# A change to a kernel

A Trainium2 kernel in Tile. Each change is traced through the code before it is run; then its result is given, and at the end why.

## The reference

~~~python
import math
import jax, jax.numpy as jnp
from jax import lax
import numpy as np
D_MODEL = 1024
BATCH = 1
SEQ = 1024
DEPTH = 1
PLE_DIM = 256
MIX_WIDTH = D_MODEL
POOL_WIDTH = MIX_WIDTH // 2
POOL_WINDOWS = (2, 4, 8, 16)
N_POOL_GROUPS = len(POOL_WINDOWS)
POOL_GROUP = POOL_WIDTH // N_POOL_GROUPS
HEAD_DIM = 64
ATTN_WIDTH = MIX_WIDTH - POOL_WIDTH
N_Q_HEADS = ATTN_WIDTH // HEAD_DIM
N_KV_HEADS = 2
GQA_GROUP = N_Q_HEADS // N_KV_HEADS
KV_WIDTH = N_KV_HEADS * HEAD_DIM
IN_WIDTH = POOL_WIDTH + ATTN_WIDTH + 2 * KV_WIDTH
WINDOW = 128
BLOCK = 128
D_FF = 4 * D_MODEL
LN_EPS = 1e-5
DEEPNORM_ALPHA = (2 * DEPTH) ** 0.25
DEEPNORM_BETA = (8 * DEPTH) ** -0.25
NEG_INF = -1e30
kernel_name = "hymba_pool_swa_deepnorm_layer"
def layer_norm(x, g, b):
    xf = x.astype(jnp.float32)
    mu = jnp.mean(xf, axis=-1, keepdims=True)
    xc = xf - mu
    var = jnp.mean(xc * xc, axis=-1, keepdims=True)
    y = xc * lax.rsqrt(var + LN_EPS) * g.astype(jnp.float32) + b.astype(jnp.float32)
    return y.astype(x.dtype)
def alibi_slopes(n_heads):
    h = jnp.arange(1, n_heads + 1, dtype=jnp.float32)
    return jnp.exp2(-8.0 * h / n_heads)
def pool_mixer(u, w_pool, pool_scale):
    B, S, _ = u.shape
    uf = u.astype(jnp.float32)
    cs = jnp.pad(jnp.cumsum(uf, axis=1), ((0, 0), (1, 0), (0, 0)))
    t = jnp.arange(S)
    outs = []
    for g, w in enumerate(POOL_WINDOWS):
        sl = slice(g * POOL_GROUP, (g + 1) * POOL_GROUP)
        c = cs[..., sl]
        lo = jnp.maximum(t + 1 - w, 0)
        win_sum = c[:, 1:] - c[:, lo]
        count = (t + 1 - lo).astype(jnp.float32)[None, :, None]
        outs.append(win_sum / count - uf[..., sl])
    d = jnp.stack(outs, axis=2).astype(u.dtype)
    y = jnp.einsum('bsgc,gcd->bsgd', d, w_pool).reshape(B, S, POOL_WIDTH)
    return y * pool_scale
def sliding_window_attention(q, k, v, sinks):
    B, S = q.shape[:2]
    nb = S // BLOCK
    qb = q.reshape(B, nb, BLOCK, N_KV_HEADS, GQA_GROUP, HEAD_DIM)
    def band(a):
        ab = a.reshape(B, nb, BLOCK, N_KV_HEADS, HEAD_DIM)
        prev = jnp.pad(ab, ((0, 0), (1, 0), (0, 0), (0, 0), (0, 0)))[:, :-1]
        return jnp.concatenate([prev, ab], axis=2)
    kb, vb = band(k), band(v)
    scale = 1.0 / math.sqrt(HEAD_DIM)
    scores = jnp.einsum('bnqkgd,bnjkd->bnkgqj', qb, kb).astype(jnp.float32) * scale
    qi = jnp.arange(BLOCK)
    kj = jnp.arange(2 * BLOCK)
    dist = (qi[:, None] + BLOCK - kj[None, :])
    in_band = (dist >= 0) & (dist < WINDOW)
    key_pos = jnp.arange(nb)[:, None] * BLOCK - BLOCK + kj[None, :]
    mask = in_band[None] & (key_pos >= 0)[:, None, :]
    slopes = alibi_slopes(N_Q_HEADS).reshape(N_KV_HEADS, GQA_GROUP)
    bias = -slopes[:, :, None, None] * dist.astype(jnp.float32)[None, None]
    scores = jnp.where(mask[None, :, None, None], scores + bias[None, None], NEG_INF)
    sink = sinks.astype(jnp.float32).reshape(1, 1, N_KV_HEADS, GQA_GROUP, 1, 1)
    m = jnp.maximum(jnp.max(scores, axis=-1, keepdims=True), sink)
    e = jnp.exp(scores - m)
    denom = jnp.sum(e, axis=-1, keepdims=True) + jnp.exp(sink - m)
    probs = (e / denom).astype(v.dtype)
    out = jnp.einsum('bnkgqj,bnjkd->bnqkgd', probs, vb)
    return out.reshape(B, S, ATTN_WIDTH)
def setup_inputs(seed: int = 0) -> dict:
    key = jax.random.key(seed)
    ks = jax.random.split(key, 16)
    f32 = jnp.float32
    def nrm(k, shape, std):
        return jax.random.normal(k, shape, f32) * std
    return {
        "x": nrm(ks[0], (BATCH, SEQ, D_MODEL), 1.0),
        "p": nrm(ks[1], (DEPTH, BATCH, SEQ, PLE_DIM), 1.0),
        "w_in": nrm(ks[2], (DEPTH, D_MODEL, IN_WIDTH), D_MODEL ** -0.5),
        "w_pool": nrm(ks[3], (DEPTH, N_POOL_GROUPS, POOL_GROUP, POOL_GROUP), POOL_GROUP ** -0.5),
        "pool_scale": 1.0 + nrm(ks[4], (DEPTH, POOL_WIDTH), 0.1),
        "attn_sinks": nrm(ks[5], (DEPTH, N_Q_HEADS), 0.5),
        "w_out": nrm(ks[6], (DEPTH, MIX_WIDTH, D_MODEL), MIX_WIDTH ** -0.5 * DEEPNORM_BETA),
        "ln1_g": 1.0 + nrm(ks[7], (DEPTH, D_MODEL), 0.05),
        "ln1_b": nrm(ks[8], (DEPTH, D_MODEL), 0.02),
        "w_ff1": nrm(ks[9], (DEPTH, D_MODEL, D_FF), D_MODEL ** -0.5),
        "w_ff2": nrm(ks[10], (DEPTH, D_FF, D_MODEL), D_FF ** -0.5 * DEEPNORM_BETA),
        "ln2_g": 1.0 + nrm(ks[11], (DEPTH, D_MODEL), 0.05),
        "ln2_b": nrm(ks[12], (DEPTH, D_MODEL), 0.02),
        "w_ple": nrm(ks[13], (DEPTH, PLE_DIM, D_MODEL), PLE_DIM ** -0.5),
        "w_ple_gate": nrm(ks[14], (DEPTH, D_MODEL, D_MODEL), D_MODEL ** -0.5),
        "b_ple_gate": nrm(ks[15], (DEPTH, D_MODEL), 0.02),
    }
def reference(x, p, w_in, w_pool, pool_scale, attn_sinks, w_out, ln1_g, ln1_b,
              w_ff1, w_ff2, ln2_g, ln2_b, w_ple, w_ple_gate, b_ple_gate):
    B, S, _ = x.shape
    h = x
    for i in range(DEPTH):
        z = h @ w_in[i]
        u_pool = z[..., :POOL_WIDTH]
        q = z[..., POOL_WIDTH:POOL_WIDTH + ATTN_WIDTH].reshape(B, S, N_Q_HEADS, HEAD_DIM)
        k = z[..., POOL_WIDTH + ATTN_WIDTH:POOL_WIDTH + ATTN_WIDTH + KV_WIDTH].reshape(B, S, N_KV_HEADS, HEAD_DIM)
        v = z[..., POOL_WIDTH + ATTN_WIDTH + KV_WIDTH:].reshape(B, S, N_KV_HEADS, HEAD_DIM)
        y_pool = pool_mixer(u_pool, w_pool[i], pool_scale[i])
        y_attn = sliding_window_attention(q, k, v, attn_sinks[i])
        mix = jnp.concatenate([y_pool, y_attn], axis=-1) @ w_out[i]
        h = layer_norm(DEEPNORM_ALPHA * h + mix, ln1_g[i], ln1_b[i])
        ff = jnp.square(jax.nn.relu(h @ w_ff1[i])) @ w_ff2[i]
        h = layer_norm(DEEPNORM_ALPHA * h + ff, ln2_g[i], ln2_b[i])
        gate = jax.nn.sigmoid(h @ w_ple_gate[i] + b_ple_gate[i])
        h = h + gate * (p[i] @ w_ple[i])
    return h
_drawn_inputs = setup_inputs
def setup_inputs(seed=0):
    import zlib
    import numpy as np
    out = dict(_drawn_inputs(seed))
    spreads = {}
    factors = {'attn_sinks': 8.0, 'ln1_b': 3.163, 'ln2_b': 3.22, 'b_ple_gate': 8.0}
    for name, (base, spread) in spreads.items():
        noise = np.random.default_rng([zlib.crc32(name.encode()), seed]).standard_normal(out[name].shape)
        drawn = base * np.exp(spread * noise) if base else spread * noise
        out[name] = __import__('jax').numpy.asarray(drawn.astype(out[name].dtype))
    for name, factor in factors.items():
        out[name] = (out[name] * factor).astype(out[name].dtype)
    return out
~~~

## The kernel

This version passes the check below.

~~~python
import concourse.bass as bass
import concourse.tile as tile
from concourse import mybir
from concourse.masks import make_identity
from concourse._compat import with_exitstack
from contextlib import ExitStack
F32 = mybir.dt.float32
F32R = mybir.dt.float32r
AF = mybir.ActivationFunctionType
ALU = mybir.AluOpType
P = 128
D = 1024
S = 1024
HALF = 512
NT = S // P
NK = D // P
DFF = 4096
NPAIR = DFF // P // 2
NQUAD = NPAIR // 2
NH = 8
HD = 64
LN_EPS = 1e-5
ALPHA = 2.0 ** 0.25
WINDOWS = (2, 4, 8, 16)
PAD = 16
SLOPES = [2.0 ** -(h + 1) for h in range(NH)]
FIRST = ((3, 0, 1), (0, 0, 2), (1, 0, 2), (2, 0, 2), (3, 1, 2), (0, 2, 4), (1, 2, 4), (3, 2, 4), (2, 2, 4), (0, 4, 8), (3, 4, 6), (1, 4, 8), (2, 4, 8), (3, 6, 8))
PRODUCTS = {
    1: (((0, 0, 1), (1, 1, 1)), ((0, 0, 1), (1, 1, 1)), ((0, 0, 1), (1, 1, 1))),
    2: (((1, 0, 1), (1, 1, 1)), ((0, 0, 1),), ((1, 0, 1), (1, 1, -1))),
    3: (((0, 0, 1),), ((0, 1, 1), (1, 1, -1)), ((0, 1, 1),)),
    4: (((1, 1, 1),), ((1, 0, 1), (0, 0, -1)), ((1, 0, 1),)),
    5: (((0, 0, 1), (0, 1, 1)), ((1, 1, 1),), ((0, 0, -1), (0, 1, 1))),
    6: (((1, 0, 1), (0, 0, -1)), ((0, 0, 1), (0, 1, 1)), ((1, 1, 1),)),
    7: (((0, 1, 1), (1, 1, -1)), ((1, 0, 1), (1, 1, 1)), ((0, 0, 1),)),
}
SEQUENCE = (1, 5, 4, 3, 7, 6, 2)
MERGE = {7: 4, 6: 3}
QORDER = (6, 7, 0, 1, 2, 3, 4, 5)
NKEEP = 2
STEPS = {
    "a11": ("11", "A", False),
    "s2": ("T2", "B", False),
    "s3": ("T3", "Y", False),
    "s1": ("T1", "Z", False),
    "a12": ("21", "A", True),
    "s4": ("22", "Z", True),
    "a22": ("T4", "Y", True),
}
BLOCK = {"a11": 0, "a12": 1, "a21": 2, "a22": 3}
NPRE = 8
PLAIN = 4
HALVES = (slice(0, HALF), slice(HALF, D))
NLAST = NPAIR - 4
AHEAD = 4
@with_exitstack
def layer(ctx, tc, xT, x, pT, w_in, w_pool, pscale, sinks, w_out, ln1, w1, w2, ln2, w_ple, w_gate, bgate, bias, rcount, out):
    nc = tc.nc
    PSUM = bass.MemoryType.PSUM
    cp = ctx.enter_context(tc.tile_pool(name="cp", bufs=1))
    sb = ctx.enter_context(tc.tile_pool(name="sb", bufs=1))
    uid = [0]
    def nm(s):
        uid[0] += 1
        return f"{s}_{uid[0]}"
    def big(shape, dt=F32R):
        return sb.tile(shape, dt, tag="c", bufs=6, name=nm("c"))
    def wt(shape, dt=F32R):
        return sb.tile(shape, dt, tag="w", bufs=2, name=nm("w"))
    def nat(shape, dt=F32):
        return sb.tile(shape, dt, tag="n", bufs=8, name=nm("n"))
    def stage(shape):
        return sb.tile(shape, F32, tag="st", bufs=2, name=nm("st"))
    def small(shape):
        return cp.tile(shape, F32, tag="sm", bufs=10, name=nm("sm"))
    def high(dst, src, scale=None):
        if scale is None:
            nc.scalar.copy(out=dst, in_=src)
        else:
            nc.scalar.mul(out=dst, in_=src, mul=scale)
    def low(eng, dst, src, hi):
        return eng.tensor_tensor(out=dst, in0=src, in1=hi.bitcast(F32), op=ALU.subtract)
    def load_split(dst_h, dst_l, src, shape, eng, st=None, queue=None):
        st = stage(shape) if st is None else st
        load = (queue or nc.sync).dma_start(out=st, in_=src)
        high(dst_h, st)
        low(eng, dst_l, st, dst_h)
        return load
    def mm3(o, ah, al, bh, bl, first, last, more=False):
        nc.tensor.matmul(o, ah, bh, start=first, stop=False, skip_group_check=more)
        nc.tensor.matmul(o, ah, bl, start=False, stop=False, skip_group_check=more)
        nc.tensor.matmul(o, al, bh, start=False, stop=last, skip_group_check=more)
    def add(o, a, b, op=ALU.add):
        nc.vector.tensor_tensor(out=o, in0=a, in1=b, op=op)
    ident = cp.tile([P, P], F32, name="ident")
    make_identity(nc, ident)
    mhalf = cp.tile([P, 1], F32, name="mhalf")
    nc.vector.memset(mhalf, -0.5)
    small([P, 16])
    cp.tile([P, 56], F32, name="pad0")
    nat([P, D])
    stage([P, D])
    wt([P, 2, NK, P])
    h_dram = [tc.dram_tile([P, D], F32, name=f"hd{n}") for n in range(NT)]
    t_dram = [tc.dram_tile([P, 4, 2 * P], F32, name=f"td{n}") for n in range(2 * NT)]
    s_dram = [tc.dram_tile([P, 2, HALF], F32, name=f"sd{q}") for q in range(NQUAD - NKEEP)]
    g_dram = {t: [tc.dram_tile([P, 2, HALF], F32, name=f"g{t}{i}") for i in range(2)] for t in ("T1", "T2", "T3", "T4")}
    f_dram = [tc.dram_tile([P, 2, 2, 2, HALF], F32, name=f"fd{q}") for q in range(NQUAD - NKEEP)]
    pa_ctx = ExitStack()
    pa = pa_ctx.enter_context(tc.tile_pool(name="pa", bufs=1))
    ps_ctx = ExitStack()
    ps = ps_ctx.enter_context(tc.tile_pool(name="ps", bufs=1, space=PSUM))
    def keep(shape, dt=F32R):
        return pa.tile(shape, dt, tag="k", bufs=3, name=nm("k"))
    def tmp(shape, dt=F32):
        return pa.tile(shape, dt, tag="tmp", bufs=1, name=nm("tmp"))
    def row(shape, dt=F32):
        return pa.tile(shape, dt, tag="h", bufs=6, name=nm("h"))
    wp = pa.tile([P, 2, 4, P], F32R, name="wp")
    tmp([P, 2, HALF])
    row([P, PAD + HALF])
    halo = pa.tile([P, 4, PAD], F32, name="halo")
    sink_sb = pa.tile([P, NH], F32, name="sink_sb")
    psc = pa.tile([P, 4], F32, name="psc")
    rc = pa.tile([P, PAD], F32, name="rc")
    nd = pa.tile([P, 2 * P], F32, name="nd")
    pa.tile([P, HALF], F32, tag="yl", bufs=1, name=nm("yl"))
    pa.tile([P, 64], F32, name="pad")
    keep([P, 2, 2, HALF])
    pa.tile([P, 2, 4, P], F32R, tag="pp", bufs=2, name=nm("pp"))
    def acc_ps():
        return ps.tile([P, HALF], F32, tag="mm", bufs=3, name=nm("mm"))
    def tr_ps():
        return ps.tile([P, 4, P], F32, tag="pt", bufs=2, name=nm("pt"))
    xs = [[big([P, 2, 4, HALF]) for _ in range(2)] for _ in range(2)]
    def load_x(t):
        for kp in range(4):
            d = xs[t][kp // 2][:, :, (kp % 2) * 2 : (kp % 2) * 2 + 2, :]
            load_split(d[:, 0], d[:, 1], xT[t, kp], None, nc.vector, nat([P, 2, HALF]))
    def z_mm(o, w, t, k):
        xk = xs[t][k // 4]
        mm3(o, w[:, 0, k, :], w[:, 1, k, :], xk[:, 0, k % 4, :], xk[:, 1, k % 4, :], k == 0, k == NK - 1)
    loads = []
    def z_tile(c, t, home=None):
        w = (home or wt)([P, 2, NK, P])
        loads.append(load_split(w[:, 0], w[:, 1], w_in[c], [P, NK, P], nc.vector))
        o = acc_ps()
        for k in range(NK):
            z_mm(o, w, t, k)
        return o
    def z_first():
        w = [wt([P, 2, NK, P]) for _ in range(2)] + [big([P, 2, NK, P])]
        raw = [stage([P, NK, P]) for _ in range(2)]
        xr = [nat([P, 2, HALF]) for _ in range(4)]
        raw.append(nat([P, NK, P]))
        def w_part(c, a, b):
            load_split(w[c][:, 0, a:b], w[c][:, 1, a:b], w_in[c, :, a:b], None, nc.vector, raw[c][:, a:b], nc.scalar if a == 0 else None)
        def x_part(a, b):
            d = xs[0][a // 4][:, :, a % 4 : a % 4 + b - a, :]
            load_split(d[:, 0], d[:, 1], xT[0, a // 2, :, a % 2 : a % 2 + b - a, :], None, nc.vector, xr[a // 2][:, a % 2 : a % 2 + b - a])
        for c, a, b in FIRST:
            if c < 3:
                w_part(c, a, b)
            else:
                x_part(a, b)
        os = [acc_ps() for _ in range(3)]
        for k in range(NK - 2):
            for c in range(3):
                z_mm(os[c], w[c], 0, k)
        for c in range(3):
            for k in range(NK - 2, NK):
                z_mm(os[c], w[c], 0, k)
        return os
    KH = [None] * 2
    def keys(t, o):
        KH[t] = keep([P, 2, 2, HALF])
        for g in range(2):
            r = slice(g * HD, (g + 1) * HD)
            high(KH[t][0:HD, 0, g, :], o[r, :])
            high(KH[t][HD:P, 0, g, :], o[r, :])
            low(nc.vector, KH[t][0:HD, 1, g, :], o[r, :], KH[t][0:HD, 0, g, :])
            low(nc.vector, KH[t][HD:P, 1, g, :], o[r, :], KH[t][HD:P, 0, g, :])
    VV = [None]
    def values(t, o):
        if t == 0:
            VV[0] = keep([P, NT, 2, 2, HD])
        vt = row([P, HALF])
        copied = nc.scalar.copy(out=vt, in_=o)
        pv = tr_ps()
        for b in range(4):
            nc.tensor.transpose(pv[:, b, :], vt[:, b * P : (b + 1) * P], ident)
        v4 = pv.rearrange("p b (g d) -> p b g d", g=2)
        dst = VV[0][:, 4 * t : 4 * t + 4]
        for g in range(2):
            high(dst[:, :, g, 0, :], v4[:, :, g, :])
            low(nc.vector, dst[:, :, g, 1, :], v4[:, :, g, :], dst[:, :, g, 0, :])
        return copied
    QQ = [[None] * 4 for _ in range(2)]
    def queries(t, half):
        for j in (2 * half, 2 * half + 1):
            o = first[2] if t == j == 0 else z_tile(2 + j, t, big if t == 0 and j == 1 else None)
            q = nat([P, 2, HALF], F32R)
            QQ[t][j] = q
            for i in range(2):
                r = slice(i * HD, (i + 1) * HD)
                sc = HD ** -0.5 / SLOPES[2 * j + i]
                high(q[0:HD, i, :], o[r, :], sc)
                nc.vector.scalar_tensor_tensor(
                    out=q[HD:P, i, :], in0=o[r, :], scalar=sc, in1=q[0:HD, i, :].bitcast(F32),
                    op0=ALU.mult, op1=ALU.subtract,
                )
    mixA = [None] * 2
    def attention(n):
        t, c = n // 4, (n % 4) * P
        yt = pa.tile([P, 4, P], F32, tag="y", bufs=2, name=nm("y"))
        lo = 0 if n else 1
        k0 = lo * P
        for g in range(2):
            e = pa.tile([P, 4, 2 * P + 1], F32, tag="e", bufs=2, name=nm("e"))
            st = small([P, 16])
            for j in range(2):
                s = ps.tile([P, 2, 2 * P], F32, tag="s", bufs=2, name=nm("s"))
                for i in range(2):
                    ql = QQ[t][2 * g + j][:, i, c : c + P]
                    if n % 4:
                        parts = [(slice(0, 2 * P), KH[t], c - P, 2 * P)]
                    elif n:
                        parts = [(slice(0, P), KH[t - 1], HALF - P, P), (slice(P, 2 * P), KH[t], c, P)]
                    else:
                        parts = [(slice(P, 2 * P), KH[t], c, P)]
                    for dst, kt, kk, kn in parts:
                        nc.tensor.matmul(s[:, i, dst], ql, kt[:, 0, g, kk : kk + kn], start=True, stop=False)
                        nc.tensor.matmul(s[:, i, dst], ql, kt[:, 1, g, kk : kk + kn], start=False, stop=True)
                for i in range(2):
                    h = 4 * g + 2 * j + i
                    nc.vector.tensor_tensor_reduce(
                        out=e[:, 2 * j + i, k0 : 2 * P], in0=s[:, i, k0 : 2 * P], in1=nd[:, k0 : 2 * P],
                        scale=-SLOPES[h], scalar=sink_sb[:, h : h + 1], op0=ALU.add, op1=ALU.min,
                        accum_out=st[:, 2 * j + i : 2 * j + i + 1],
                    )
            nc.gpsimd.tensor_copy(out=e[:, :, 2 * P], in_=sink_sb[:, 4 * g : 4 * g + 4])
            for i in range(4):
                nc.scalar.activation(
                    out=e[:, i, k0 : 2 * P + 1], in_=e[:, i, k0 : 2 * P + 1], func=AF.Exp,
                    bias=st[:, i : i + 1], scale=-1.0, accum_out=st[:, 8 + i : 9 + i],
                )
            nc.vector.reciprocal(out=st[:, 12:16], in_=st[:, 8:12])
            for i in range(4):
                nc.vector.tensor_scalar(
                    out=e[:, i, k0 : 2 * P], in0=e[:, i, k0 : 2 * P], scalar1=st[:, 12 + i : 13 + i], scalar2=None, op0=ALU.mult
                )
            av = ps.tile([P, HALF], F32, tag="av", bufs=1, name=nm("av"))
            for kb in range(lo, 2):
                pt = tr_ps()
                for i in range(4):
                    nc.tensor.transpose(pt[:, i, :], e[:, i, kb * P : (kb + 1) * P], ident)
                pp = pa.tile([P, 2, 4, P], F32R, tag="pp", bufs=2, name=nm("pp"))
                high(pp[:, 0], pt)
                low(nc.vector, pp[:, 1], pt, pp[:, 0])
                blk = n - 1 + kb
                nc.tensor.matmul(av, VV[0][:, blk, g], pp[:, 0], start=(kb == lo), stop=False)
                nc.tensor.matmul(av, VV[0][:, blk, g], pp[:, 1], start=False, stop=(kb == 1))
            yl = pa.tile([P, HALF], F32, tag="yl", bufs=1, name=nm("yl"))
            nc.scalar.copy(out=yl[0:HD], in_=av[HD:P, :])
            nc.vector.tensor_tensor(
                out=yt[g * HD : (g + 1) * HD].rearrange("p a b -> p (a b)"), in0=av[0:HD, :], in1=yl[0:HD], op=ALU.add
            )
        if n % 4 == 0:
            mixA[t] = big([P, 2, 4, HALF])
        m = mixA[t]
        high(m[:, 0, :, c : c + P], yt)
        low(nc.gpsimd, m[:, 1, :, c : c + P], yt, m[:, 0, :, c : c + P])
    mixP = [None] * 2
    nc.gpsimd.memset(halo, 0.0)
    steps = [(gi, t) for t in range(2) for gi in (3, 2, 1, 0)]
    ahead = []
    def pooling(n):
        for _ in range(n):
            while steps and len(ahead) < 2:
                gi, t = steps.pop(0)
                ahead.append((gi, t, z_tile(6 + gi, t)))
            pool_group(*ahead.pop(0))
    def pool_group(gi, t, o):
        win = WINDOWS[gi]
        u = row([P, PAD + HALF])
        nc.gpsimd.tensor_copy(out=u[:, 0:PAD], in_=halo[:, gi, :])
        nc.scalar.copy(out=u[:, PAD:], in_=o)
        if t == 0:
            nc.gpsimd.tensor_copy(out=halo[:, gi, :], in_=u[:, HALF : HALF + PAD])
        sums = [row([P, PAD + HALF]) for _ in range(2)]
        cur, a, side = 1, u, 0
        while cur < win:
            d0 = 2 * cur - 1
            b = sums[side]
            nc.gpsimd.tensor_tensor(out=b[:, d0:], in0=a[:, d0:], in1=a[:, d0 - cur : PAD + HALF - cur], op=ALU.add)
            a, side, cur = b, 1 - side, 2 * cur
        dd = sums[side][:, PAD:]
        nc.vector.scalar_tensor_tensor(
            out=dd, in0=a[:, PAD:], scalar=1.0 / win, in1=u[:, PAD:], op0=ALU.mult, op1=ALU.subtract
        )
        if t == 0:
            f = win - 1
            nc.gpsimd.tensor_tensor(out=dd[:, 0:f], in0=a[:, PAD : PAD + f], in1=rc[:, 0:f], op=ALU.mult)
            nc.gpsimd.tensor_tensor(out=dd[:, 0:f], in0=dd[:, 0:f], in1=u[:, PAD : PAD + f], op=ALU.subtract)
        dT = tmp([P, 2, HALF], F32R)
        high(dT[:, 0], dd)
        low(nc.vector, dT[:, 1], dd, dT[:, 0])
        y = acc_ps()
        mm3(y, wp[:, 0, gi, :], wp[:, 1, gi, :], dT[:, 0], dT[:, 1], True, True)
        if mixP[t] is None:
            mixP[t] = big([P, 2, 4, HALF])
        m = mixP[t]
        high(m[:, 0, gi, :], y, psc[:, gi : gi + 1])
        nc.vector.scalar_tensor_tensor(
            out=m[:, 1, gi, :], in0=y, scalar=psc[:, gi : gi + 1], in1=m[:, 0, gi, :].bitcast(F32),
            op0=ALU.mult, op1=ALU.subtract,
        )
    pz = tr_ps()
    for b in range(16):
        nc.tensor.transpose(pz[:, b % 4, :], ident, ident)
    first = z_first()
    keys(0, first[0])
    nc.sync.dma_start(out=sink_sb, in_=sinks.partition_broadcast(P))
    nc.vector.tensor_scalar(out=sink_sb, in0=sink_sb, scalar1=-1.0, scalar2=None, op0=ALU.mult)
    nc.sync.dma_start(out=psc, in_=pscale)
    nc.sync.dma_start(out=rc, in_=rcount.partition_broadcast(P))
    nc.sync.dma_start(out=nd, in_=bias)
    copied = values(0, first[1])
    hn = [None] * NT
    def layer_norm(y, gb, root=False):
        st = small([P, 2, 6])
        for i in range(2):
            nc.vector.bn_stats(out=st[:, i, :], in_=y[:, i * HALF : (i + 1) * HALF])
        mv = small([P, 8])
        nc.vector.bn_aggr(out=mv[:, 0:2], in_=st.rearrange("p a b -> p (a b)"))
        v, r0, e, r, m = (mv[:, i : i + 1] for i in range(2, 7))
        nc.vector.tensor_scalar(out=v, in0=mv[:, 1:2], scalar1=LN_EPS, scalar2=None, op0=ALU.add)
        if root:
            nc.vector.reciprocal(out=r0, in_=v)
            nc.scalar.activation(out=r0, in_=r0, func=AF.Sqrt)
        else:
            nc.gpsimd.tensor_tensor(out=r0, in0=v, in1=mhalf, op=ALU.pow)
        nc.vector.scalar_tensor_tensor(out=e, in0=r0, scalar=v, in1=r0, op0=ALU.mult, op1=ALU.mult)
        nc.vector.tensor_scalar(out=e, in0=e, scalar1=-0.5, scalar2=1.5, op0=ALU.mult, op1=ALU.add)
        nc.vector.tensor_tensor(out=r, in0=r0, in1=e, op=ALU.mult)
        nc.vector.tensor_scalar(out=m, in0=mv[:, 0:1], scalar1=-1.0, scalar2=None, op0=ALU.mult)
        nc.scalar.activation(out=y, in_=y, func=AF.Identity, bias=m, scale=1.0)
        nc.vector.scalar_tensor_tensor(out=y, in0=y, scalar=r, in1=gb[0], op0=ALU.mult, op1=ALU.mult)
        add(y, y, gb[1])
    def flip(y, b, t, d):
        b4 = b.rearrange("p (q k c) -> p q k c", q=4, k=NK)
        nc.vector.transpose(out=b4, in_=y.rearrange("p (k q r) -> p q k r", k=NK, q=4))
        nc.sync.dma_start(out=d, in_=b.rearrange("p (q e) -> p q e", q=4))
        for q in range(4):
            nc.sync.dma_start(
                out=t[32 * q : 32 * q + 32].rearrange("r (R e) -> r R e", R=4),
                in_=d[:, q].rearrange("(R r) e -> r R e", R=4),
            )
        return t.rearrange("p (R k c) -> p R k c", R=4, k=NK)
    def tr_av():
        return ps.tile([P, 4, P], F32, tag="av", bufs=1, name=nm("av"))
    def transposed(y, j, pt):
        for k in range(4):
            kt = 4 * j + k
            nc.tensor.transpose(pt[:, k, :], y[:, kt * P : (kt + 1) * P], ident)
        return pt
    def out_load(dst, dh, kk, st, eng):
        load_split(dst[:, 0], dst[:, 1], w_out[dh, kk], None, eng, st)
    def out_mm(o, n, k, w):
        m = (mixP if k < 4 else mixA)[n // 4]
        c = (n % 4) * P
        mm3(o, m[:, 0, k % 4, c : c + P], m[:, 1, k % 4, c : c + P], w[:, 0, k % 2, :], w[:, 1, k % 2, :], k == 0, k == NK - 1)
    def residual(n, dh, o):
        v = hn[n][:, dh * HALF : (dh + 1) * HALF]
        nc.vector.scalar_tensor_tensor(out=v, in0=v, scalar=ALPHA, in1=o, op0=ALU.mult, op1=ALU.add)
    def out_left(t, staging, eng, room=None):
        blocks = range(4 * t, 4 * t + 4)
        os = [acc_ps() for _ in range(3)]
        os.append(ps.tile([P, HALF], F32, tag="s", bufs=2, name=nm("s")))
        for k in range(NK):
            if k % 2 == 0:
                w = room[:, k // 2 - 2] if room is not None and k > 3 else wt([P, 2, 2, HALF])
                out_load(w, 0, k // 2, staging(), eng)
            for n in blocks:
                out_mm(os[n % 4], n, k, w)
        return os
    def residual_load(t):
        for n in range(4 * t, 4 * t + 4):
            hn[n] = nat([P, D])
            nc.sync.dma_start(out=hn[n], in_=x[n * P : (n + 1) * P, :])
    def residual_left(t, os):
        for n in range(4 * t, 4 * t + 4):
            residual(n, 0, os[n % 4])
    wo = []
    def out_right(n):
        o = acc_ps()
        for k in range(NK):
            out_mm(o, n, k, wo[k // 4][:, k // 2 % 2])
        residual(n, 1, o)
    queries(0, 0)
    load_x(1)
    with tc.issue_after(copied.ins):
        queries(0, 1)
    attention(0)
    queries(1, 0)
    attention(1)
    load_split(wp[:, 0], wp[:, 1], w_pool, [P, 4, P], nc.gpsimd)
    keys(1, z_tile(0, 1))
    attention(2)
    queries(1, 1)
    pooling(1)
    attention(3)
    values(1, z_tile(1, 1))
    pooling(1)
    attention(4)
    pooling(2)
    attention(5)
    pooling(2)
    attention(6)
    pooling(2)
    left = out_left(0, lambda: stage([P, 2, HALF]), nc.vector)
    with tc.issue_after(loads[-1].ins):
        residual_load(0)
    attention(7)
    residual_left(0, left)
    pa_ctx.close()
    p1 = ctx.enter_context(tc.tile_pool(name="p1", bufs=1, reuse_waits="tile"))
    def temp(shape=(P, HALF)):
        return p1.tile(list(shape), F32, tag="t", bufs=6, name=nm("t"))
    def part(shape=(P, 2, 4, P), dt=F32R):
        return p1.tile(list(shape), dt, tag="ws", bufs=6, name=nm("ws"))
    def wide(tag, shape, dt):
        return p1.tile(shape, dt, tag=tag, bufs=1, name=nm(tag))
    X = {}
    def block(name, i, c):
        return X[name][:, i, :, c * P : (c + 1) * P].bitcast(F32)
    def split_to(name, c, src, eng):
        cs = slice(c * P, (c + 1) * P)
        dh = X[name][:, 0, :, cs]
        high(dh, src)
        return low(eng, X[name][:, 1, :, cs], src, dh)
    def norm1(n):
        t, c = n // 4, n % 4
        layer_norm(hn[n], gb1)
        a = transposed(hn[n], 0, tr_ps())
        b = transposed(hn[n], 1, tr_av())
        nc.scalar.mul(out=hn[n], in_=hn[n], mul=ALPHA)
        nc.scalar.dma_start(out=h_dram[n], in_=hn[n])
        if t == 0:
            if c < 3:
                nc.scalar.copy(out=pre[:, 4 + c].rearrange("p (k t) -> p k t", k=4), in_=a)
            split_to("11", c, a, nc.vector)
            split_to("21", c, b, nc.vector)
        else:
            r12, t1, t2 = temp((P, 4, P)), temp((P, 4, P)), nat([P, 4, P])
            nc.scalar.copy(out=r12, in_=a)
            if c < 3:
                add(t1, a, pre[:, 4 + c].rearrange("p (k t) -> p k t", k=4), ALU.subtract)
            else:
                for i in range(2):
                    add(t1, t1 if i else a, block("11", i, c), ALU.subtract)
            add(t2, b, t1, ALU.subtract)
            split_to("22", c, b, nc.vector)
            add(r12, b, r12, ALU.subtract)
            split_to("T1", c, t1, nc.vector)
            split_to("T2", c, t2, nc.vector)
            diff[c] = t2, split_to("T3", c, r12, nc.vector)
    diff = {}
    def last_sum(c):
        t2 = diff[c][0]
        for i in range(2):
            add(t2, block("21", i, c), t2, ALU.add if i else ALU.subtract)
        split_to("T4", c, t2, nc.vector)
    lows = []
    def w_split(src):
        s = part()
        high(s[:, 0], src)
        lows.append(low(nc.vector, s[:, 1], src, s[:, 0]))
        return s
    def prod(o, s, name, more=False):
        xb = X[name]
        for k in range(4):
            mm3(o, s[:, 0, k, :], s[:, 1, k, :], xb[:, 0, k, :], xb[:, 1, k, :], k == 0 and not more, k == 3, more)
    def relu2(dst, src):
        nc.scalar.activation(out=dst, in_=src, func=AF.Relu)
        nc.scalar.activation(out=dst, in_=dst, func=AF.Square)
    def early(p):
        r = part(dt=F32) if p < 2 else wt([P, 2, 4, P], F32)
        nc.sync.dma_start(out=r, in_=w1[p, :, 0:2])
        s = [w_split(r[:, i]) for i in range(2)]
        o = acc_ps()
        prod(o, s[0], "11")
        nc.scalar.copy(out=pre[:, p], in_=o)
        def rest():
            prod(o, s[1], "21", True)
            v = temp()
            relu2(v, o)
            nc.gpsimd.dma_start(out=f_dram[p // 2][:, 0, 0, p % 2], in_=v)
        return rest
    for j in range(2):
        w = big([P, 2, 2, 2, HALF])
        for i in range(2):
            out_load(w[:, i], 1, 2 * j + i, stage([P, 2, HALF]), nc.vector)
        wo.append(w)
    gb1 = [stage([P, D]) for _ in range(2)]
    for j in range(2):
        nc.sync.dma_start(out=gb1[j], in_=ln1[j].partition_broadcast(P))
    for n in range(4):
        out_right(n)
    X["11"], X["21"] = (big([P, 2, 4, HALF]) for _ in range(2))
    pre = wide("pre", [P, NPRE, HALF], F32)
    os = out_left(1, lambda: nat([P, 2, HALF]), nc.vector, wide("x7", [P, 2, 2, 2, HALF], F32R))
    residual_load(1)
    for n in range(4):
        norm1(n)
    residual_left(1, os)
    for n in range(4, NT):
        out_right(n)
    X["22"] = wide("x7", [P, 2, 4, HALF], F32R)
    for name in ("T1", "T2", "T3", "T4"):
        X[name] = big([P, 2, 4, HALF])
    rest = early(0)
    for p in range(1, NPRE + 1):
        if p % 2 and p // 2 < 4:
            norm1(4 + p // 2)
        after = early(p) if p < NPRE else None
        rest()
        rest = after
    ps_ctx.close()
    pf = ctx.enter_context(tc.tile_pool(name="pf", bufs=1, space=PSUM, reuse_waits="tile"))
    def bank(shape=(P, HALF)):
        return pf.tile(list(shape), F32, tag="f", bufs=8, name=nm("f"))
    raws, sums = {}, {}
    def source(p, name):
        first = p >= NLAST and name in ("a11", "a12")
        if (p, first) not in raws:
            r = raws[p, first] = wt([P, 2 if first else 4, 4, P], F32)
            nc.sync.dma_start(out=r, in_=w1[p, :, 0:2] if first else w1[p])
        r = raws[p, first]
        if name in BLOCK:
            return r[:, BLOCK[name]]
        if name == "s2":
            sums[p] = stage([P, 2, 4, P])
            add(sums[p][:, 0], r[:, 2], r[:, 3])
            add(sums[p][:, 1], sums[p][:, 0], r[:, 0], ALU.subtract)
        elif name == "s3":
            add(r[:, 2], r[:, 0], r[:, 2], ALU.subtract)
            return r[:, 2]
        elif name == "s4":
            add(sums[p][:, 1], r[:, 1], sums[p][:, 1], ALU.subtract)
        return sums[p][:, 0 if name == "s1" else 1]
    FF = {}
    def hidden_block(p, m, n, make):
        key = (p // 2, m, n)
        if key not in FF:
            FF[key] = nat([P, 2, HALF])
        dst = FF[key][:, p % 2, :]
        make(dst)
        if p % 2 and p // 2 < NQUAD - NKEEP:
            nc.gpsimd.dma_start(out=f_dram[p // 2][:, m, n], in_=FF[key])
            if n == 1:
                made.append(key)
                if len(made) % 2 == 0:
                    late.append(lambda q=p // 2: hidden_sum(q))
    made, late, sums_a = [], [], {}
    def weight_sums(k):
        r = [part((P, 2, HALF), F32) for _ in range(2)]
        for i in range(2):
            nc.sync.dma_start(out=r[i], in_=w_gate[(4 * i + k) * P : (4 * i + k + 1) * P, :].rearrange("p (h c) -> p h c", h=2))
        add(r[0][:, 0], r[0][:, 1], r[0][:, 0], ALU.subtract)
        add(r[0][:, 1], r[1][:, 1], r[0][:, 1], ALU.subtract)
        add(r[1][:, 1], r[1][:, 1], r[0][:, 0], ALU.subtract)
        add(r[1][:, 0], r[1][:, 0], r[1][:, 1], ALU.subtract)
        for name, i, h in (("T1", 0, 0), ("T3", 0, 1), ("T2", 1, 1), ("T4", 1, 0)):
            nc.sync.dma_start(out=g_dram[name][k // 2][:, k % 2], in_=r[i][:, h])
    def hidden_sum(q):
        v = FF[q, 0, 1]
        add(v, v, FF[q, 1, 1])
        nc.gpsimd.dma_start(out=s_dram[q], in_=v)
    B, U = {}, {}
    def square_sum(u, o):
        def make(dst):
            add(dst, u, o)
            relu2(dst, dst)
        return make
    def square_sum_v(u, o):
        def make(dst):
            add(dst, u, o)
            nc.vector.scalar_tensor_tensor(out=dst, in0=dst, scalar=0.0, in1=dst, op0=ALU.max, op1=ALU.mult)
        return make
    def finish(p, name):
        if name == "a11":
            U[p, 1] = temp()
            nc.scalar.copy(out=U[p, 1], in_=B[p, "A"])
        elif name == "s2":
            U[p, 2] = temp()
            add(U[p, 2], pre[:, p] if p < NPRE else U[p, 1], B[p, "B"])
        elif name == "s3":
            U[p, 3] = temp()
            add(U[p, 3], U[p, 2], B[p, "Y"])
        elif name == "s1":
            hidden_block(p, 1, 1, square_sum(U[p, 3], B[p, "Z"]))
        elif name == "a12":
            hidden_block(p, 0, 0, lambda dst: relu2(dst, B[p, "A"]))
        elif name == "a22":
            hidden_block(p, 1, 0, square_sum(U[p, 2], B[p, "Y"]))
        else:
            hidden_block(p, 0, 1, square_sum_v(U[p, 2], B[p, "Z"]))
    firsts = ("a11", "a12")
    others = [name for name in STEPS if name not in firsts]
    order = []
    order += [(p, name) for p in range(2) for name in others[:-1]] + [(p, others[-1]) for p in range(2)]
    for p in range(2, NLAST):
        order += [(p, name) for name in STEPS if p >= NPRE or name not in firsts]
    for p in (NLAST, NLAST + 2):
        order += [(p + j, name) for name in firsts for j in range(2)]
    order += [(p, name) for p in (NLAST, NLAST + 1) for name in others]
    order += [(p, name) for name in others for p in (NLAST + 2, NLAST + 3)]
    def incoming(shape=(P, 2, HALF)):
        return part(shape, F32)
    units = [(i, q) for i in SEQUENCE for q in QORDER]
    blocks, operands = {}, {}
    def fetch(u):
        i, q = units[u]
        tb = PRODUCTS[i][1]
        first = begin[:, u] if u < 4 else incoming()
        nc.sync.dma_start(out=first, in_=w2[q, tb[0][0], tb[0][1]])
        blocks[u] = [first]
        if len(tb) == 2:
            src = w2[q, tb[1][0], tb[1][1]]
            if tb[1][2] == 1:
                nc.gpsimd.dma_start(out=first, in_=src, accum_op=ALU.add)
            else:
                second = incoming()
                nc.sync.dma_start(out=second, in_=src)
                blocks[u].append(second)
    def fetch_sum(u):
        i, q = units[u]
        if i == 2 and q < NQUAD - NKEEP:
            sums_a[u] = stage([P, 2, HALF])
            nc.sync.dma_start(out=sums_a[u], in_=s_dram[q])
    ready = {}
    for i in range(len(order) + AHEAD):
        if i == order.index((NLAST, "a11")):
            begin = wide("pre", [P, 4, 2, HALF], F32)
            for u in range(4):
                fetch(u)
        if i < len(order):
            with tc.issue_after((diff[3][1] if i == AHEAD else lows[-1]).ins):
                ready[i] = w_split(source(*order[i]))
        if i < AHEAD:
            continue
        p, name = order[i - AHEAD]
        xb, where, more = STEPS[name]
        if not more:
            B[p, where] = bank()
        prod(B[p, where], ready.pop(i - AHEAD), xb, more)
        if late and p % 2 == 0 and name == "s3":
            late.pop(0)()
        if 6 <= p < 10 and name == "s1":
            weight_sums(p - 6)
        finish(p, name)
        if i - AHEAD < 4:
            with tc.issue_after(diff[3][1].ins):
                last_sum(i - AHEAD)
    hidden = {}
    def hid(q, t, k):
        return hidden[q][:, k, t] if q in hidden else FF[q, k, t]
    SIGN = {1: ALU.add, -1: ALU.subtract}
    right = wide("x7", [P, 2, 2, 2, HALF], F32R)
    def split2(s, src):
        high(s[:, 0], src)
        lows.append(low(nc.vector, s[:, 1], src, s[:, 0]))
        return s
    def prepare(u):
        i, q = units[u]
        ta = PRODUCTS[i][0]
        a = hid(q, *ta[0][:2])
        if u in sums_a:
            a = sums_a.pop(u)
        elif len(ta) == 2:
            sa = stage([P, 2, HALF])
            add(sa, a, hid(q, *ta[1][:2]), SIGN[ta[1][2]])
            a = sa
        b = blocks[u]
        if len(b) == 2:
            add(b[0], b[0], b[1], ALU.subtract)
        operands[u] = split2(wt([P, 2, 2, HALF]), a), split2(right[:, u % 2], b[0])
    def multiply(u, banks):
        i, q = units[u]
        a, b = operands.pop(u)
        first, last, more = q == QORDER[0], q == QORDER[-1], i in MERGE
        for r in range(2):
            for c in range(4):
                cs = slice(c * P, (c + 1) * P)
                mm3(banks[c], a[:, 0, r, cs], a[:, 1, r, cs], b[:, 0, r, :], b[:, 1, r, :], first and r == 0 and not more, last and r == 1, more)
    acc = []
    def gather(i, c, bk):
        copies = {}
        for t, dh, sign in PRODUCTS[i][2]:
            n, cs = 4 * t + c, slice(dh * HALF, (dh + 1) * HALF)
            if n < len(acc):
                add(acc[n][:, cs], acc[n][:, cs], bk, SIGN[sign])
                continue
            if sign not in copies:
                copies[sign] = temp()
                high(copies[sign], bk, None if sign == 1 else -1.0)
            nc.gpsimd.dma_start(out=h_dram[n][:, cs], in_=copies[sign], accum_op=ALU.add)
    gates = {}
    def gate_load(j):
        if j == 0:
            gates["b"] = nat([P, D])
            nc.sync.dma_start(out=gates["b"], in_=bgate.partition_broadcast(P))
        w = gates[j] = big([P, 2, 2, D] if j > 3 else [P, 2, 4, HALF])
        if j > 3:
            for k in range(2):
                load_split(w[:, 0, k], w[:, 1, k], (w_ple, pT)[j - 4][k * P : (k + 1) * P, :], None, nc.vector, incoming((P, D)))
        else:
            for i in range(2):
                ks = slice(2 * i, 2 * i + 2)
                load_split(w[:, 0, ks], w[:, 1, ks], gate_rows(4 * (j % 2) + 2 * i, 2, HALVES[j // 2]), None, nc.vector, incoming())
    def gate_rows(k, n, cs):
        return w_gate[k * P : (k + n) * P, cs].rearrange("(k p) c -> p k c", p=P)
    flipped = {}
    def gate_flip(n):
        flipped[n] = flip(acc[n], nat([P, D]), nat([P, D]), t_dram[NT + n])
    def gate_in(n):
        h2 = [part((P, NK, P)) for _ in range(2)]
        dh, dl = (h.rearrange("p k (R c) -> p R k c", R=4) for h in h2)
        src = flipped.pop(n)
        high(dh, src)
        low(nc.vector, dl, src, dh)
        return h2
    def norm2(n):
        layer_norm(acc[n], gb2, n < 4)
    def residual_back(count):
        for n in range(len(acc), len(acc) + count):
            acc.append(nat([P, D]))
            nc.sync.dma_start(out=acc[n], in_=h_dram[n])
    prepare(0)
    banks_of, pending = {}, []
    for u, (i, q) in enumerate(units):
        k = QORDER.index(q)
        if u < NQUAD - NKEEP:
            hidden[u] = big([P, 2, 2, 2, HALF], F32)
            nc.sync.dma_start(out=hidden[u], in_=f_dram[u])
        if u == 4:
            quarter = wide("pre", [P, 4, D], F32)
            for n in range(4):
                acc.append(quarter[:, n])
                nc.sync.dma_start(out=acc[n], in_=h_dram[n])
        if i == 5 and k == 2:
            residual_back(2)
        if 4 <= u + 3 < len(units):
            fetch(u + 3)
        if u + 2 < len(units):
            fetch_sum(u + 2)
        if u + 1 < len(units):
            prepare(u + 1)
        if k == 0:
            banks_of[i] = banks_of[MERGE[i]] if i in MERGE else [bank() for _ in range(4)]
        if i == 2 and k == 7:
            h2s = [gate_in(0)]
            gate_flip(1)
        multiply(u, banks_of[i])
        if i != 2 or k >= 5:
            for _ in range(2 if i == 2 else 1):
                if pending:
                    with tc.issue_after(lows[-1].ins):
                        pending.pop(0)()
        if k == 7:
            pending += [lambda c=c, i=i: gather(i, c, banks_of[i][c]) for c in range(4)]
        if i == 6:
            if k == 0:
                gb2 = [incoming((P, D)) for _ in range(2)]
                for j in range(2):
                    nc.sync.dma_start(out=gb2[j], in_=ln2[j].partition_broadcast(P))
            if k in (3, 6):
                norm2(k // 3 - 1)
        if i == 2:
            if k in (1, 4):
                norm2(2 + k // 3)
            if k == 2:
                residual_back(2)
            if k >= 2:
                gate_load(k - 2)
            if k == 4:
                gate_flip(0)
    for piece in pending:
        piece()
    b3, wl, pTs = gates["b"], gates[4], gates[5]
    W = {"11": gates[0], "21": gates[1], "12": gates[2], "22": gates[3]}
    def ple(n, cs):
        o = bank()[:, 0 : cs.stop - cs.start]
        for k in range(2):
            pk = pTs[:, :, k, n * P : (n + 1) * P]
            mm3(o, pk[:, 0], pk[:, 1], wl[:, 0, k, cs], wl[:, 1, k, cs], k == 0, k == 1)
        return o
    def close(n, cs, sg, pl):
        nc.scalar.activation(out=sg, in_=sg, func=AF.Sigmoid)
        nc.vector.tensor_tensor(out=sg, in0=sg, in1=pl, op=ALU.mult)
        nc.vector.tensor_tensor(out=sg, in0=sg, in1=acc[n][:, cs], op=ALU.add)
        nc.sync.dma_start(out=out[n * P : (n + 1) * P, cs], in_=sg)
    def gate(h2, i):
        o = bank()
        for k in range(NK):
            w = W["12"[k // 4] + "12"[i]]
            mm3(o, h2[0][:, k, :], h2[1][:, k, :], w[:, 0, k % 4], w[:, 1, k % 4], k == 0, k == NK - 1)
        return o
    def plain(n):
        h2 = h2s[n]
        def result(i, gt, pl):
            sg = temp()
            add(sg, b3[:, HALVES[i]], gt)
            close(n, HALVES[i], sg, pl)
        if n == 0:
            gts = [gate(h2, i) for i in range(2)]
            for i in range(2):
                result(i, gts[i], ple(n, HALVES[i]))
        else:
            for i in (0, 1) if n < PLAIN - 1 else (1, 0):
                pl = ple(n, HALVES[i])
                result(i, gate(h2, i), pl)
    def split_k(name, ks, src):
        dst = W[name]
        if isinstance(dst, list):
            dst, ks = dst[ks.start // 2], slice(ks.start % 2, ks.start % 2 + ks.stop - ks.start)
        high(dst[:, 0, ks], src)
        low(nc.vector, dst[:, 1, ks], src, dst[:, 0, ks])
    def sum_load(name, i, st=None):
        r = incoming()
        nc.sync.dma_start(out=r, in_=g_dram[name][i])
        split_k(name, slice(2 * i, 2 * i + 2), r)
    def turned(f, i):
        return f[:, :, 4 * i : 4 * i + 4, :]
    def token_sums(n):
        f = [flipped.pop(n), flipped.pop(n + 1)]
        s = part((P, 2, HALF), F32).rearrange("p s (R k c) -> p s R k c", R=4, k=4)
        s1, s2, s3 = s[:, 0], s[:, 1], turned(f[1], 0)
        add(s1, turned(f[1], 0), turned(f[1], 1))
        add(s2, s1, turned(f[0], 0), ALU.subtract)
        add(s3, turned(f[0], 0), turned(f[1], 0), ALU.subtract)
        return f, s1, s2, s3
    def tokens(src):
        s = part()
        d = s.rearrange("p h k (R c) -> p h R k c", R=4)
        high(d[:, 0], src)
        low(nc.vector, d[:, 1], src, d[:, 0])
        return s
    def gate_prod(o, s, name, more=False, cs=slice(0, HALF)):
        o = o[:, 0 : cs.stop - cs.start]
        for k in range(4):
            w, j = (W[name], k) if not isinstance(W[name], list) else (W[name][k // 2], k % 2)
            mm3(o, s[:, 0, k, :], s[:, 1, k, :], w[:, 0, j, cs], w[:, 1, j, cs], k == 0 and not more, k == 3, more)
    def pair(n):
        f, s1, s2, s3 = sums_of.pop(n)
        left, right_ = HALVES
        parts = 2 if n == NT - 2 else 1
        pieces = [slice(i * HALF // parts, (i + 1) * HALF // parts) for i in range(parts)]
        a = tokens(turned(f[0], 0))
        b = tokens(s2)
        A, u, ur, u4 = bank(), temp(), temp(), temp()
        gate_prod(A, a, "11")
        nc.scalar.copy(out=u, in_=A)
        c = tokens(s1)
        Bk = bank()
        gate_prod(Bk, b, "T2")
        add(u, u, Bk)
        add(ur, u, b3[:, right_])
        add(u, u, b3[:, left])
        d = tokens(turned(f[0], 1))
        add(s2, turned(f[0], 1), s2, ALU.subtract)
        Z = bank()
        gate_prod(Z, c, "T1")
        add(u4, ur, Z)
        if n == PLAIN:
            W["T3"] = big([P, 2, 4, HALF])
            for i in range(2):
                sum_load("T3", i)
        e = tokens(s3)
        p11 = ple(n, left)
        gate_prod(A, d, "21", True)
        v = temp()
        add(v, b3[:, left], A)
        close(n, left, v, p11)
        if n == PLAIN:
            W["T4"] = wide("pre", [P, 2, 4, HALF], F32R)
            for i in range(2):
                sum_load("T4", i)
        g = tokens(s2)
        Y = [bank() for _ in pieces]
        for y, cs in zip(Y, pieces):
            gate_prod(y, e, "T3", False, cs)
        p22 = ple(n + 1, right_)
        for y, cs in zip(Y, pieces):
            add(u4[:, cs], u4[:, cs], y[:, 0 : cs.stop - cs.start])
        close(n + 1, right_, u4, p22)
        h = tokens(turned(f[1], 1))
        p12 = ple(n, right_)
        gate_prod(Z, g, "22", True)
        add(ur, ur, Z)
        close(n, right_, ur, p12)
        for y, cs in zip(Y, pieces):
            p21 = ple(n + 1, cs) if cs.stop < HALF or n < NT - 2 else None
            gate_prod(y, h, "T4", True, cs)
            add(u[:, cs], u[:, cs], y[:, 0 : cs.stop - cs.start])
            close(n + 1, cs, u[:, cs], p21 if p21 is not None else ple(n + 1, cs))
    sums_of = {}
    for n in range(4, NT):
        norm2(n)
    for n in range(PLAIN):
        if n + 1 < PLAIN:
            h2s.append(gate_in(n + 1))
        if n + 2 < NT:
            gate_flip(n + 2)
        plain(n)
        if n == 2:
            W["T2"] = [wt([P, 2, 2, HALF]) for _ in range(2)]
            W["T1"] = wide("x7", [P, 2, 4, HALF], F32R)
            for name in ("T2", "T1"):
                for i in range(2):
                    sum_load(name, i)
    sums_of[PLAIN] = token_sums(PLAIN)
    for n in range(PLAIN, NT, 2):
        if n + 2 < NT:
            for i in range(2):
                gate_flip(n + 2 + i)
        pair(n)
        if n + 2 < NT:
            sums_of[n + 2] = token_sums(n + 2)
_NAMES = ["xT", "x", "pT", "w_in", "w_pool", "pscale", "sinks", "w_out", "ln1", "w1", "w2", "ln2", "w_ple", "w_gate", "bgate", "bias", "rcount"]
def _layout(x, p, w_in, w_pool, pool_scale, attn_sinks, w_out, ln1_g, ln1_b, w_ff1, w_ff2, ln2_g, ln2_b, w_ple, w_ple_gate, b_ple_gate):
    import numpy as np
    x, p, w_in, w_pool, w_out, w_ff1, w_ff2, w_ple, w_ple_gate = (np.asarray(a) for a in (x, p, w_in, w_pool, w_out, w_ff1, w_ff2, w_ple, w_ple_gate))
    xT = x[0].T.reshape(4, 2, P, 2, HALF).transpose(3, 0, 2, 1, 4)
    win = w_in[0].reshape(NK, P, 10, P).transpose(2, 1, 0, 3)[[8, 9, 4, 5, 6, 7, 0, 1, 2, 3]]
    wpool = w_pool[0].transpose(1, 0, 2)
    psc = np.asarray(pool_scale)[0].reshape(4, P).T
    rows = np.concatenate([np.arange(512)] + [512 + h * HD + np.arange(HD) for i in range(4) for h in (i, 4 + i)])
    wo = w_out[0][rows].reshape(4, 2, P, 2, HALF).transpose(3, 0, 2, 1, 4)
    w1 = w_ff1[0].reshape(2, 4, P, NPAIR, 2, P).transpose(3, 2, 4, 0, 1, 5).reshape(NPAIR, P, 4, 4, P)
    w2 = w_ff2[0].reshape(NQUAD, 2, 2, P, 2, HALF).transpose(0, 2, 4, 3, 1, 5)
    dist = np.arange(P)[:, None] + P - np.arange(2 * P)[None, :]
    band = (dist >= 0) & (dist < P)
    bias = np.where(band, -dist, -1e33).astype(np.float32)
    rcount = (1.0 / np.arange(1, PAD + 1)).astype(np.float32)
    return {
        "xT": xT, "x": x[0], "pT": p[0, 0].T, "w_in": win, "w_pool": wpool, "pscale": psc, "sinks": np.asarray(attn_sinks)[0],
        "w_out": wo, "ln1": np.stack([np.asarray(ln1_g)[0], np.asarray(ln1_b)[0]]), "w1": w1, "w2": w2,
        "ln2": np.stack([np.asarray(ln2_g)[0], np.asarray(ln2_b)[0]]), "w_ple": w_ple[0], "w_gate": w_ple_gate[0],
        "bgate": np.asarray(b_ple_gate)[0], "bias": bias, "rcount": rcount,
    }
def kernel(**inputs):
    import numpy as np
    import concourse.bacc as bacc
    from concourse.bass_utils import run_bass_kernel_spmd
    nc = bacc.Bacc("TRN2", target_bir_lowering=False, num_devices=1, dynamic_dma_scratch_size=1024)
    arrays, args = {}, []
    laid = _layout(**inputs)
    for name in _NAMES:
        a = np.ascontiguousarray(laid[name])
        arrays[f"in_{name}"] = a
        args.append(nc.dram_tensor(f"in_{name}", a.shape, mybir.dt.from_np(a.dtype), kind="ExternalInput").ap())
    out = nc.dram_tensor("out_0", (S, D), F32, kind="ExternalOutput").ap()
    with tile.TileContext(nc, schedule_with_timeline_sim=True) as tc:
        layer(tc, *args, out)
    r = run_bass_kernel_spmd(nc, [arrays], core_ids=[0])
    return r.results[0]["out_0"].reshape(1, S, D)
~~~

## The check

Each version is built for the chip and then run in the instruction-level simulator with its race detector on. The run must end, and the outputs must be finite and agree with the reference within bounds. A version can fail by a data race, a semaphore race, a deadlock, NaN or inf, wrong values, a read of memory that it has not written, or a refusal by the build. The simulator fills memory that was never written with NaN and refuses most reads of bytes that still belong to an earlier tile. Tile gives a tile its slot at its first write; tiles of one tag take their slots in the order in which the code first writes them, while other ready work may be reordered; a deadlock over slots is found when the kernel is built.

## Change 1, to the kernel above

~~~diff
--- before.py
+++ after.py
@@ -563,10 +563,12 @@
                 if len(made) % 2 == 0:
                     late.append(lambda q=p // 2: hidden_sum(q))
     made, late, sums_a = [], [], {}
-    def weight_sums(k):
+    def weight_rows(k):
         r = [part((P, 2, HALF), F32) for _ in range(2)]
         for i in range(2):
             nc.sync.dma_start(out=r[i], in_=w_gate[(4 * i + k) * P : (4 * i + k + 1) * P, :].rearrange("p (h c) -> p h c", h=2))
+        return r
+    def weight_sums(k, r):
         add(r[0][:, 0], r[0][:, 1], r[0][:, 0], ALU.subtract)
         add(r[0][:, 1], r[1][:, 1], r[0][:, 1], ALU.subtract)
         add(r[1][:, 1], r[1][:, 1], r[0][:, 0], ALU.subtract)
@@ -655,21 +657,23 @@
         if not more:
             B[p, where] = bank()
         prod(B[p, where], ready.pop(i - AHEAD), xb, more)
-        if late and p % 2 == 0 and name == "s3":
+        if late and p % 2 == 0 and name == "a12":
             late.pop(0)()
-        if 6 <= p < 10 and name == "s1":
-            weight_sums(p - 6)
+        if 6 <= p < 10 and name == "s2":
+            rows = weight_rows(p - 6)
+        if 6 <= p < 10 and name == "a22":
+            weight_sums(p - 6, rows)
         finish(p, name)
         if i - AHEAD < 4:
             with tc.issue_after(diff[3][1].ins):
                 last_sum(i - AHEAD)
-    hidden = {}
+    hidden, highs = {}, []
     def hid(q, t, k):
         return hidden[q][:, k, t] if q in hidden else FF[q, k, t]
     SIGN = {1: ALU.add, -1: ALU.subtract}
     right = wide("x7", [P, 2, 2, 2, HALF], F32R)
     def split2(s, src):
-        high(s[:, 0], src)
+        highs.append(nc.scalar.copy(out=s[:, 0], in_=src))
         lows.append(low(nc.vector, s[:, 1], src, s[:, 0]))
         return s
     def prepare(u):
@@ -783,7 +787,8 @@
             if k == 2:
                 residual_back(2)
             if k >= 2:
-                gate_load(k - 2)
+                with tc.issue_after(highs[-1].ins), tc.issue_after(lows[-1].ins):
+                    gate_load(k - 2)
             if k == 4:
                 gate_flip(0)
     for piece in pending:
~~~

### Trace

**Step 1. The diff by hunk.**
- `weight_sums(k)` is split into `weight_rows(k)`, which takes two "ws" tiles and two loads from `w_gate`, and `weight_sums(k, r)`, which does four adds and four stores to `g_dram`.
- The guard that pops `late` moves from `name == "s3"` to `name == "a12"`. This touches "n" tiles, `s_dram`, and the vector and gpsimd streams.
- `weight_rows` now runs at "s2" and `weight_sums` at "a22", for p from 6 to 9.
- `highs` is a new list. `split2` records `nc.scalar.copy` in it instead of calling `high`.
- `gate_load(k - 2)` now sits inside two `issue_after` blocks.

**Step 2. The split of `weight_sums`: does `rows` always match its k?**
`rows` is set at (p, "s2") and read at (p, "a22"). For p from 6 to 9 the order comes from `for p in range(2, NLAST)`, which takes each p to its end before the next. For p = 6 and 7 the names are s2, s3, s1, s4, a22. For p = 8 and 9 they are a11, s2, s3, s1, a12, s4, a22. So `rows` is always assigned by the same p, and every k from 0 to 3 occurs once. The eight `g_dram` half tiles keep their writers, and they are read only at `sum_load`, much later. Names and values hold.

**Step 3. Do the "ws" slots (6) run out while rows are held?**
At (6, "s2"), `ready` holds the four following weights: s3, s1, s4 and a22 of p = 6. With two rows that makes six. The next `w_split` needs a seventh slot. It gets one when `prod` for s3 finishes. That product needs only its own already split weights, X and a bank, and nothing in it waits on the later `w_split`.
After that the live set is s1, s4, a22, one new weight and two rows, which is six again. Three trips on, a22 multiplies and frees its weight, and the adds and stores free the rows. For p = 8 the four weights ahead at s2 are s3, s1, a12 and s4, with the same result. This can stall the split stream, but no cycle appears.

**Step 4. The `late` guard: at which trips does it now fire?**
Entries come from `hidden_block`, under `if p % 2 and p // 2 < NQUAD - NKEEP` and n == 1. NPAIR is 16, NQUAD is 8 and NKEEP is 2, so q runs from 0 to 5. Each q records two keys, (1,1) at s1 and (0,1) at s4 of odd p. The second brings one append, so six lambdas are made, at p = 1, 3, 5, 7, 9 and 11.

The old guard met "s3" at even p = 2, 4, 6, 8, 10 and 12, each after the matching append. That is six pops.

The new guard needs (p, "a12") in `order` with p even:
- p = 0: `others` excludes "a12", so it never occurs.
- p = 2, 4, 6: the filter is `if p >= NPRE or name not in firsts`, with NPRE = 8 and `firsts = ("a11", "a12")`. "a12" is dropped.
- p = 8: present. `late` holds q = 0, 1, 2, 3, and q = 0 is popped.
- p = 10: present. q = 4 was added at p = 9, and q = 1 is popped.
- p = 12: present once, in the loop over `(NLAST, NLAST + 2)`. q = 5 was added at p = 11, and q = 2 is popped.
- p = 14: present once, and q = 3 is popped.

That is four pops for six entries. The lambdas for q = 4 and q = 5 stay in the list. After the loop no printed line calls `late` again.

**Step 5. Who reads what those two calls would have written?**
The only writer of `s_dram[q]` is `nc.gpsimd.dma_start(out=s_dram[q], in_=v)` in `hidden_sum`. The reader is `fetch_sum`: `if i == 2 and q < NQUAD - NKEEP`, then `nc.sync.dma_start(out=sums_a[u], in_=s_dram[q])`. SEQUENCE ends with 2 and QORDER contains 4 and 5, so the units (2, 4) and (2, 5) are u = 54 and u = 55. Both load a DRAM tile that nothing wrote.
`prepare` then prefers that tile (`if u in sums_a: a = sums_a.pop(u)`) over adding the hidden blocks. It is split and multiplied into the banks of product 2, which `gather` adds to `acc`. No branch bypasses the load, so it happens on every schedule.

**Step 6. Do the delayed pops also close a cycle over "n" slots (8)?**
For q = 0 to 3 the (0,0) block goes out through `early`, so each q takes three "n" tiles, (1,1), (0,1) and (1,0). The first two stay live until `hidden_sum(q)`. At (6, "a22") the tile for (3, 1, 0) is wanted, while q = 0 to 3 hold 2 × 4 = 8 tiles. In code order `hidden_sum(0)` comes only at (8, "a12").
That call, however, takes no new slot. It is an in-place add into `FF[0, 0, 1]` and one store, and its inputs are complete long before. It is under no `issue_after`, so as ready work it can be placed earlier. The same pinch returns at (8, "s4"): q = 1 to 3 hold six tiles, (4,1,1) and (4,0,0) hold two more, and the release needs `hidden_sum(1)` from (10, "a12"), which is also ready. A build deadlock is possible if the scheduler does not hoist these adds, but no dependency forces one.

**Step 7. `highs` and the fenced `gate_load`.**
`nc.scalar.copy(out=..., in_=...)` is what `high` does with no scale, so the operands are unchanged: SBUF float32 in, an F32R tile out. `highs` has entries from `prepare(0)` on, well before i == 2 and k >= 2. `copied.ins` shows that a scalar copy returns an object with `.ins`.
Could the two fences form a loop? The recorded copy and subtract belong to `prepare(u + 1)`. They need a "w" slot and `right[:, (u + 1) % 2]`, free after earlier multiplies, and none of that needs the gate tiles of this trip. The gate splits only queue behind them on ScalarE and VectorE. This hunk closes.

**Step 8. Weighing.**
The certain fault is the read of `s_dram[4]` and `s_dram[5]` with no write, since the "a12" trigger exists at only four even p. The slot pressure of step 6 could surface earlier, at the build, but hoistable ready work relieves it, so it ranks second. If the unwritten bytes are merely carried on, they are NaN and would reach `acc`, the same fault seen later. The forecast is a failure by a read of never-written memory.

Verdict before the run: it reads memory that it has not written, or goes out of bounds (chance of passing: 3 in 100).

### Result

The version produced NaN or inf.

~~~text
NonfiniteError: sd4_103 has 131072 nan elements, 100%
~~~

## Trying a fix

Steps 4 and 5 found this fault. `sd4_103` is `s_dram[4]`, and its 131072 NaN elements are all of 128 x 2 x 512, so `hidden_sum(4)` never ran. A repair has to supply six pops; "a12" is absent at p = 2, 4 and 6.

~~~diff
--- before.py
+++ after.py
@@ -658,5 +658,5 @@
             B[p, where] = bank()
         prod(B[p, where], ready.pop(i - AHEAD), xb, more)
-        if late and p % 2 == 0 and name == "a12":
+        if late and p % 2 == 0 and name == ("a12" if p >= NPRE else "s3"):
             late.pop(0)()
         if 6 <= p < 10 and name == "s2":
~~~

The guard fires at "s3" for p = 2, 4 and 6 and at "a12" for p = 8, 10 and 12, each after the matching append, so all six sums are stored before the units that load them. At most one earlier q keeps its two summed "n" tiles, which also relieves the pinch of step 6. The remaining risk is the untested rest of the change: two rows held among six "ws" slots, and the nested fences around `gate_load`. Both traced clean, so a pass is likely. Chance of passing: 88 in 100.

The patched version passed the check.

The run confirms that with all six sums stored the program passes. It was not run on a chip. The patch cures the fault, because the missing stores are issued again. It gives up part of the change: at p = 2, 4 and 6 the pop returns to "s3". A single name from `others`, met at all six p, would be another place to mend. Neither the split of `weight_sums` nor the fences were run alone, so they are not proven separately.

## Why change 1 failed

The rule that decides comes from the code: every DRAM tile that is loaded needs its store issued, so the pops from `late` have to match the entries appended. Before the change, "s3" protected these lines, since it belongs to `others` and is never filtered out by `NPRE`. On a chip, stale HBM bytes would enter product 2 in place of the sums, giving wrong output (not run).

The trace in hindsight. The forecast of a failure was right, and by the true cause, but the verdict named the class of a read of unwritten memory, while the result is classed as NaN or inf. Steps 4 and 5 decided it and hold. One detail of step 7 is false at u = 55: `if u + 1 < len(units)` does not hold there, so the recorded copy and subtract are those of `prepare(55)`; its conclusion stands.

Step 8 left open where the fault shows; the message names the DRAM tile itself, not `acc`. The first run also answers the slot doubts of steps 3 and 6: the program was built, so no slot deadlock was found. Step 6 leaned on the scheduler hoisting ready adds, and the build is consistent with that. In the patched version q = 0 is popped at (2, "s3"), so that backlog is absent. The pass of the patched version, which keeps the held rows and the fences, agrees with the conclusions of steps 3 and 7.

To carry over. When a change moves the trigger that drains a list of deferred stores, count how often the new condition is met over the whole order against the number of entries appended, and name each later reader of an entry left over.
